# A change to a kernel

A Trainium2 kernel in Tile for eight cores. Each change is traced through the code before it is run; then its result is given, and at the end why.

## The inputs

From the reference program:

~~~python
D_MODEL = 4096
BATCH = 1
SEQ = 256
DEPTH = 1
MLA_HEADS = 16
Q_LORA_RANK = 1024
KV_LORA_RANK = 512
QK_NOPE_DIM = 128
QK_ROPE_DIM = 64
QK_HEAD_DIM = QK_NOPE_DIM + QK_ROPE_DIM
V_HEAD_DIM = 128
MLA_WIDTH = MLA_HEADS * V_HEAD_DIM
ROPE_THETA = 10000.0
Q_BLOCK = 128
DIL_GROUPS = ((128, 1), (512, 4), (2048, 16))
N_DIL_GROUPS = 3
DSWA_HEADS_PER_GROUP = 8
DSWA_HEADS = N_DIL_GROUPS * DSWA_HEADS_PER_GROUP
DSWA_HEAD_DIM = 128
DSWA_QKV_WIDTH = DSWA_HEADS * DSWA_HEAD_DIM
DSWA_WIDTH = DSWA_HEADS_PER_GROUP * DSWA_HEAD_DIM
REL_BUCKETS = 32
REL_MAX_DISTANCE = 1024
DEEPNORM_ALPHA = (2.0 * DEPTH) ** 0.25
DEEPNORM_BETA = (8.0 * DEPTH) ** -0.25
LN_EPS = 1e-5
RMS_EPS = 1e-6
NEG_INF = -1e30
IN_SPLITS = (
    Q_LORA_RANK,
    KV_LORA_RANK + QK_ROPE_DIM,
    DSWA_QKV_WIDTH,
    DSWA_QKV_WIDTH,
    DSWA_QKV_WIDTH,
    MLA_WIDTH,
    DSWA_WIDTH,
    D_MODEL,
    D_MODEL,
)
IN_WIDTH = sum(IN_SPLITS)
DSWA_V_START = IN_OFFSETS[3]
~~~

## The kernel

This version passes the check below.

~~~python
import math
import numpy as np
import ml_dtypes
from concourse import mybir, bass
BF = mybir.dt.bfloat16
F32 = mybir.dt.float32
ACT = mybir.ActivationFunctionType
ALU = mybir.AluOpType
AX = mybir.AxisListType
EN = mybir.EngineType
CORES = ("core_a", "core_b", "hbm")
GROUP = [list(range(8))]
ALPHA = 2.0 ** 0.25
S, D = 256, 4096
O_KV, O_DQ, O_DK, O_DV = 1024, 1600, 4672, 7744
O_GM, O_GD, O_RM, O_RD = 10816, 12864, 13888, 17984
def input_shard_spec():
    return {
        "x": (None, None, CORES),
        "emb_ln_g": (CORES,),
        "emb_ln_b": (CORES,),
        "w_q_b": (None, None, CORES),
        "w_kv_b": (None, None, CORES),
        "w_o_mla": (None, None, CORES),
        "w_o_dswa": (None, None, CORES),
        "w_out": (None, None, CORES),
        "rel_bias": (None, CORES),
        "ln_g": (None, CORES),
        "ln_b": (None, CORES),
    }
def _bias_select():
    rel = np.arange(-255, 256)
    n = np.abs(rel)
    nf = np.maximum(n, 1).astype(np.float32)
    large = 8 + (np.log(nf / np.float32(8)) / np.float32(math.log(1024 / 8)) * np.float32(8)).astype(np.int32)
    large = np.minimum(large, 15)
    bucket = np.where(rel > 0, 16, 0) + np.where(n < 8, n, large)
    m = np.zeros((35, 511), np.float32)
    m[bucket, np.arange(511)] = 1.0
    for g, (w, dil) in enumerate(((128, 1), (512, 4), (2048, 16))):
        half = w // (2 * dil)
        ok = (n % dil == 0) & (n // dil <= half)
        m[32 + g] = ~ok
    return m.astype(ml_dtypes.bfloat16)
def _group_select():
    m = np.zeros((3, 24), np.float32)
    for h in range(24):
        m[h // 8, h] = -1e30
    return m.astype(ml_dtypes.bfloat16)
def _rope_table():
    pos = np.arange(S, dtype=np.float32)
    inv = (1.0 / (np.float32(10000.0) ** (np.arange(0, 64, 2, dtype=np.float32) / np.float32(64)))).astype(np.float32)
    ang = (pos[:, None] * inv[None, :]).astype(np.float32)
    c, s = np.cos(ang).T, np.sin(ang).T
    cos = np.concatenate([c, c, c, c], 0)
    sin = np.concatenate([s, -s, s, -s], 0)
    return np.stack([cos, sin], 1).astype(np.float32)
def kernel(tc, ins, outs):
    nc = tc.nc
    pid = nc.partition_id()
    v, sc, te, gp, sy = nc.vector, nc.scalar, nc.tensor, nc.gpsimd, nc.sync
    out = outs[0][0]
    x = ins["x"][0]
    win = ins["w_in"][0]
    c_sel = nc.inline_tensor(_bias_select(), "bias_select")
    c_grp = nc.inline_tensor(_group_select(), "group_select")
    c_rope = nc.inline_tensor(_rope_table(), "rope_table")
    eye = np.eye(128, dtype=np.float32)
    c_id = nc.inline_tensor(np.concatenate([eye, eye[::-1]], 1).astype(ml_dtypes.bfloat16), "ident_flip")
    toe = nc.dram_tensor("toeplitz", [3, 511], BF)
    with tc.sbuf_pool(name="lay", bufs=1) as lay, \
            tc.sbuf_pool(name="one", bufs=1) as one, \
            tc.sbuf_pool(name="wp", bufs=7) as wp, \
            tc.sbuf_pool(name="tmp", bufs=2) as tmp, \
            tc.psum_pool(name="acc", bufs=4) as accp, \
            tc.psum_pool(name="att", bufs=2) as attp, \
            tc.psum_pool(name="tp", bufs=2) as tpp, \
            tc.manual_schedule(engines={EN.PE, EN.SP, EN.Activation, EN.DVE}):
        def T(shape, dt, name):
            return one.tile(shape, dt, name=name)
        def L(shape, dt, name, offset):
            return lay.tile(shape, dt, name=name, offset=offset)
        streams = iter(range(99))
        def gather(dst, src):
            with tc.collective(replica_groups=GROUP, shared_outs=[dst], sems=1, stream="s%d" % next(streams)) as cc:
                (r,) = cc.sems
                inc = cc.remote_dma_broadcast_einops(dst, src, remote_sem=r, repeat="R p f -> S p R f")
                cc.wait_inc(r, inc, acquire=[dst])
        def after(inst, other):
            tc.add_manual_dep(inst.ins, other.ins.name,
                              mybir.DependencyInfo(mybir.DependencyClass.Sync, mybir.DependencyReason.DATA),
                              reason="bandwidth")
        xo = L([128, 2, 512], BF, "xo", 66336)
        rows = T([8, 128], BF, "rows")
        rows2 = T([12, 128], BF, "rows2")
        ident_flip = T([128, 256], BF, "ident_flip")
        ident, flip = ident_flip[:, 0:128], ident_flip[:, 128:256]
        sy.dma_start(out=xo[:, 0, :], in_=x[0:128, :])
        sc.dma_start(out=xo[:, 1, :], in_=x[128:256, :])
        sc.dma_start(out=ident_flip[:], in_=c_id[:, :])
        sc.dma_start(out=rows[0:4, :], in_=ins["emb_ln_g"][:].rearrange("(a b) -> a b", b=128))
        sc.dma_start(out=rows[4:8, :], in_=ins["emb_ln_b"][:].rearrange("(a b) -> a b", b=128))
        wqk = L([128, 4, 1600], BF, "wqk", 0)
        for k in range(4):
            sy.dma_start(out=wqk[:, k, :], in_=win[bass.ds(pid * 512 + k * 128, 128), 0:1600])
        gp.dma_start(out=rows2[0:8, :], in_=ins["q_a_norm_g"][0].rearrange("(a b) -> a b", b=128))
        gp.dma_start(out=rows2[8:12, :], in_=ins["kv_a_norm_g"][0].rearrange("(a b) -> a b", b=128))
        sel = T([35, 511], BF, "sel")
        gp.dma_start(out=sel[:], in_=c_sel[:, :])
        hsel = T([35, 3], BF, "hsel")
        gp.dma_start(out=hsel[0:32, :], in_=ins["rel_bias"][:, :])
        gp.dma_start(out=hsel[32:35, :], in_=c_grp[:, bass.ds(pid * 3, 3)])
        def load_w(src, off, width, ks, kc, gates=()):
            res = []
            for i, k in enumerate(range(0, ks, kc)):
                t = wp.tile([128, kc, width], BF, name="w", tag="w")
                cols = src[k * 128:(k + kc) * 128, :] if off is None else src[k * 128:(k + kc) * 128, bass.ds(off, width)]
                d = sy.dma_start(out=t[:], in_=cols.rearrange("(k p) n -> p k n", p=128))
                for at, g in gates:
                    if at == i:
                        after(d, g)
                res.append(t)
            return lambda k: res[k // kc][:, k % kc, :]
        warm = T([128, 512], BF, "warm")
        v.memset(warm[:], 0.0)
        wact = T([128, 1], F32, "wact")
        sc.activation(wact[:], warm[:, 0:1], ACT.Exp)
        def warm_up(n):
            a = accp.tile([128, 512], F32, name="a", tag="acc")
            for _ in range(n):
                te.matmul(a[:], warm[:, 0:128], warm[:], start=True, stop=True)
        warm_up(9)
        stp = T([128, 2, 6], F32, "stp")
        for t in range(2):
            bn = v.bn_stats(stp[:, t, :], xo[:, t, :])
        stev = T([128, 8, 2, 6], F32, "stev")
        gather(stev[:].rearrange("p r t f -> p r (t f)"), stp[:].rearrange("p t f -> p (t f)"))
        nhalf = T([128, 2], F32, "nhalf")
        gp.memset(nhalf[:], -0.5)
        onesf = T([128, 128], F32, "onesf")
        gp.memset(onesf[:], 1.0)
        onesb = T([128, 1], BF, "onesb")
        gp.memset(onesb[:], 1.0)
        rs = L([128, 8, 442], F32, "rs", 12800)
        gp.memset(rs[:, :, 384:416], 0.0)
        gwb = T([128, 13, 2], F32, "gwb")
        gp.memset(gwb[:, 12, :], 0.0)
        gcol = T([128, 21], F32, "gcol")
        gp.memset(gcol[:, 20:21], 1.0)
        identf = T([128, 128], F32, "identf")
        gp.tensor_copy(identf[:], ident)
        prow = tpp.tile([128, 8], BF, name="prow", tag="tp")
        te.transpose(prow[:], rows[:], ident[0:8, 0:8])
        v.tensor_copy(gcol[:, 0:8], prow[:])
        xg = L([128, 2, 4, 258], BF, "xg", 62208)
        xg_ready = None
        gp.memset(xg[:, 1, :, 256:258], 0.0)
        for i in range(2):
            px = tpp.tile([128, 2, S], BF, name="px", tag="tp")
            for k in range(2):
                for t in range(2):
                    te.transpose(px[:, k, t * 128:(t + 1) * 128], xo[:, t, (2 * i + k) * 128:(2 * i + k + 1) * 128], ident)
            for k in range(2):
                sc.activation(xg[:, 0, 2 * i + k, 0:256], px[:, k, :], ACT.Copy, scale=gcol[:, 2 * i + k:2 * i + k + 1])
            for k in range(2):
                g = v.scalar_tensor_tensor(xg[:, 1, 2 * i + k, 0:256], px[:, k, :], gcol[:, 2 * i + k:2 * i + k + 1],
                                           xg[:, 0, 2 * i + k, 0:256], op0=ALU.mult, op1=ALU.subtract)
                xg_ready = xg_ready or g
        v.tensor_copy(xg[:, 0, :, 256], gcol[:, 0:4])
        v.tensor_copy(xg[:, 0, :, 257], gcol[:, 4:8])
        def bias_rows():
            pv = tpp.tile([3, 511], F32, name="pv", tag="tp")
            te.matmul(pv[:], hsel[:], sel[:], start=True, stop=True)
            vb = T([3, 511], BF, "vb")
            sc.copy(vb[:], pv[:])
            sc.dma_start(out=toe[:, :], in_=vb[:])
            prow = tpp.tile([128, 12], BF, name="prow", tag="tp")
            te.transpose(prow[:], rows2[:], ident[0:12, 0:12])
            v.tensor_copy(gcol[:, 8:20], prow[:])
        def qa_tiles(ms, hooks={}):
            accs = {m: accp.tile([128, 258], F32, name="a", tag="acc") for m in ms}
            for k in range(4):
                for m in ms:
                    mw = 128 if m < 12 else 64
                    for hl in range(2):
                        te.matmul(accs[m][0:mw, :], wqk[:, k, m * 128:m * 128 + mw], xg[:, hl, k, :],
                                  start=k == 0 and hl == 0, stop=k == 3 and hl == 1)
                if k in hooks:
                    hooks[k]()
            return accs
        def qa_evict(accs):
            for m, a in accs.items():
                mw = 128 if m < 12 else 64
                src = a[0:mw, 0:256].rearrange("p (s t) -> p s t", s=8)
                if m % 2 == 0:
                    d = v.tensor_copy(rs[0:mw, :, m * 32:(m + 1) * 32], src)
                    v.tensor_copy(gwb[0:mw, m, :], a[0:mw, 256:258])
                else:
                    sc.copy(rs[0:mw, :, m * 32:(m + 1) * 32], src)
                    sc.copy(gwb[0:mw, m, :], a[0:mw, 256:258])
            return d
        mv = T([128, 2, 2], F32, "mv")
        stc = T([128, 2, 8, 6], F32, "stc")
        rstd = T([128, 2], F32, "rstd")
        nmr = T([128, 2], F32, "nmr")
        hown = T([128, 2, 512], F32, "hown")
        hto = L([128, 4, S], BF, "hto", 70432)
        def h_transposed():
            v.tensor_copy(stc[:], stev[:].rearrange("p r t f -> p t r f"))
            for t in range(2):
                v.bn_aggr(mv[:, t, :], stc[:, t, :, :])
            v.tensor_scalar(rstd[:], mv[:, :, 1], 1e-5, None, op0=ALU.add)
            gp.tensor_tensor(rstd[:], rstd[:], nhalf[:], op=ALU.pow)
            v.scalar_tensor_tensor(nmr[:], mv[:, :, 0], -1.0, rstd[:], op0=ALU.mult, op1=ALU.mult)
            sc.activation(hown[:, 0, :], xo[:, 0, :], ACT.Identity, bias=nmr[:, 0:1], scale=rstd[:, 0:1])
            v.tensor_scalar(hown[:, 1, :], xo[:, 1, :], mv[:, 1, 0:1], rstd[:, 1:2], op0=ALU.subtract, op1=ALU.mult)
            for t in range(2):
                ph = tpp.tile([128, 4, 128], F32, name="ph", tag="tp")
                for k in range(4):
                    te.transpose(ph[:, k, :], hown[:, t, k * 128:(k + 1) * 128], identf[:])
                for k in range(4):
                    dst = hto[:, k, t * 128:(t + 1) * 128]
                    if t == 0:
                        v.tensor_scalar(dst, ph[:, k, :], gcol[:, k:k + 1], gcol[:, 4 + k:5 + k], op0=ALU.mult, op1=ALU.add)
                    else:
                        sc.activation(dst, ph[:, k, :], ACT.Identity, bias=gcol[:, 4 + k:5 + k], scale=gcol[:, k:k + 1])
        first = qa_tiles(range(4), {2: h_transposed})
        qa_evict(first)
        second = qa_tiles(range(4, 6))
        hT = L([128, 32, S], BF, "hT", 29056)
        gather(hT[:].rearrange("p (r k) f -> p r (k f)", k=4), hto[:].rearrange("p k f -> p (k f)"))
        bias_rows()
        last = qa_evict(second)
        w_dq = load_w(win, pid * 384 + O_DQ, 384, 32, 8, gates=((0, xg_ready), (2, last)))
        bias = T([128, 3, 2, S], BF, "bias")
        tap = toe[:, :]
        for t in range(2):
            src = bass.AP(tap.tensor, 128 - 128 * t, [[1, 128], [511, 3], [1, S]])
            sy.dma_start(out=bias[:, :, t, :], in_=src)
        rope = T([128, 2, S], F32, "rope")
        sy.dma_start(out=rope[:], in_=c_rope[:, :, :])
        w_dk = load_w(win, pid * 384 + O_DK, 384, 32, 8)
        qa_evict(qa_tiles(range(6, 8)))
        dgs = []
        for t in range(2):
            for col in (mv[:, t, 0:1], rstd[:, t:t + 1]):
                dgs.append(tmp.tile([128, 128], F32, name="dg", bufs=4))
                v.tensor_scalar(dgs[-1][:], ident, col, None, op0=ALU.mult)
        qa_evict(qa_tiles(range(8, 10)))
        pmr = attp.tile([128, 2, S], F32, name="pmr", tag="s")
        for t in range(2):
            for i in range(2):
                te.matmul(pmr[:, i, t * 128:(t + 1) * 128], onesf[:], dgs[2 * t + i][:], start=True, stop=True)
        qa_evict(qa_tiles(range(10, 12)))
        qa_evict(qa_tiles([12]))
        v.tensor_copy(rs[:, :, 416:442], gwb[:].rearrange("p m c -> p (m c)").unsqueeze(1).to_broadcast([128, 8, 26]))
        rcv = L([128, 8, 442], F32, "rcv", 45824)
        with tc.collective(replica_groups=GROUP, shared_outs=[rcv[:]], sems=1, stream="parts") as cc:
            (r,) = cc.sems
            inc = cc.remote_dma_broadcast_einops(rcv[:], rs[:], remote_sem=r, rearrange="R p S f -> S p R f")
            cc.wait_inc(r, inc, acquire=[rcv[:]])
        mr = T([128, 2, 32], F32, "mr")
        v.tensor_copy(mr[:], pmr[:, :, bass.ds(pid * 32, 32)])
        ropo = T([128, 2, 32], F32, "ropo")
        v.tensor_copy(ropo[:], rope[:, :, bass.ds(pid * 32, 32)])
        wqb = T([128, 8, 384], BF, "wqb")
        sy.dma_start(out=wqb[:], in_=ins["w_q_b"][0].rearrange("(k p) n -> p k n", p=128))
        wkvb = T([128, 4, 512], BF, "wkvb")
        sy.dma_start(out=wkvb[:], in_=ins["w_kv_b"][0].rearrange("(k p) n -> p k n", p=128))
        w_dv = load_w(win, pid * 384 + O_DV, 384, 32, 8)
        w_gm = load_w(win, pid * 256 + O_GM, 256, 32, 16)
        w_gd = load_w(win, pid * 128 + O_GD, 128, 32, 32)
        gbo = T([128, 2, 512], BF, "gbo")
        lngb = T([128, 2, 512], BF, "lngb")
        for i, (one_gb, last_gb) in enumerate((("emb_ln_g", "ln_g"), ("emb_ln_b", "ln_b"))):
            sy.dma_start(out=gbo[:, i, :], in_=ins[one_gb][:].partition_broadcast(128))
            sy.dma_start(out=lngb[:, i, :], in_=ins[last_gb][0].partition_broadcast(128))
        wom = L([128, 16, 512], BF, "wom", 0)
        sy.dma_start(out=wom[:], in_=ins["w_o_mla"][0].rearrange("(k p) n -> p k n", p=128))
        w_r = [[load_w(win, pid * 512 + O_RM, 256, 32, 16), load_w(win, pid * 512 + O_RD, 256, 32, 16)], None]
        def proj(w, cols, hooks={}):
            accs = [accp.tile([128, S], F32, name="a", tag="acc") for _ in cols]
            for c in range(4):
                for c0, a in zip(cols, accs):
                    for k in range(c * 8, c * 8 + 8):
                        te.matmul(a[:], w(k)[:, c0:c0 + 128], hT[:, k, :], start=k == 0, stop=k == 31)
                if c in hooks:
                    hooks[c]()
            return accs
        dqT = T([128, 3, S], BF, "dqT")
        dkT = T([128, 3, S], BF, "dkT")
        dvt = T([128, 2, 384], BF, "dvt")
        def tok(ap, n):
            return ap.unsqueeze(1).to_broadcast([128, n, 32])
        def feat(ap, n):
            return ap.unsqueeze(2).to_broadcast([128, n, 32])
        for j, a in enumerate(proj(w_dq, (0, 128, 256))):
            sc.activation(dqT[:, j, :], a[:], ACT.Copy, scale=128.0 ** -0.5)
        v.tensor_tensor(rcv[:, 0:4, :], rcv[:, 0:4, :], rcv[:, 4:8, :], op=ALU.add)
        v.tensor_tensor(rcv[:, 0:2, :], rcv[:, 0:2, :], rcv[:, 2:4, :], op=ALU.add)
        qk = T([128, 442], F32, "qk")
        v.tensor_tensor(qk[:], rcv[:, 0, :], rcv[:, 1, :], op=ALU.add)
        qk3 = qk[:, 0:416].rearrange("p (m t) -> p m t", t=32)
        gwr = qk[:, 416:442].rearrange("p (m c) -> p m c", c=2)
        u = T([128, 13, 32], F32, "u")
        v.tensor_tensor(u[:], tok(mr[:, 0, :], 13), feat(gwr[:, :, 0], 13), op=ALU.mult)
        v.tensor_tensor(u[:], qk3, u[:], op=ALU.subtract)
        v.tensor_tensor(u[:], u[:], tok(mr[:, 1, :], 13), op=ALU.mult)
        v.tensor_tensor(u[:], u[:], feat(gwr[:, :, 1], 13), op=ALU.add)
        sq = T([128, 12, 32], BF, "sq")
        sc.activation(sq[:], u[:, 0:12, :], ACT.Square)
        kt = T([64, 2, 32], F32, "kt")
        kpo = u[0:64, 12, :]
        v.tensor_tensor(kt[:, 0, :], kpo, ropo[0:64, 0, :], op=ALU.mult)
        v.tensor_tensor(kt[0:32, 1, :], u[32:64, 12, :], ropo[32:64, 1, :], op=ALU.mult)
        v.tensor_tensor(kt[32:64, 1, :], u[0:32, 12, :], ropo[0:32, 1, :], op=ALU.mult)
        v.tensor_tensor(u[0:64, 12, :], kt[:, 0, :], kt[:, 1, :], op=ALU.add)
        v.tensor_copy(u[64:128, 12, :], u[0:64, 12, :])
        v.tensor_tensor(u[:, 0:12, :], u[:, 0:12, :], feat(gcol[:, 8:20], 12), op=ALU.mult)
        rr = T([32, 2], F32, "rr")
        dr = T([32, 2, 32], F32, "dr")
        def sums():
            pss = tpp.tile([32, 2], F32, name="pss", tag="tp")
            for m in range(12):
                i = 0 if m < 8 else 1
                te.matmul(pss[:, i:i + 1], sq[:, m, :], onesb[:], start=m in (0, 8), stop=m in (7, 11))
            v.tensor_scalar(rr[:, 0:1], pss[:, 0:1], 1.0 / 1024, 1e-6, op0=ALU.mult, op1=ALU.add)
            v.tensor_scalar(rr[:, 1:2], pss[:, 1:2], 1.0 / 512, 1e-6, op0=ALU.mult, op1=ALU.add)
            gp.tensor_tensor(rr[:], rr[:], nhalf[0:32, :], op=ALU.pow)
            for i in range(2):
                v.tensor_scalar(dr[:, i, :], ident[0:32, 0:32], rr[:, i:i + 1], None, op0=ALU.mult)
        apk = T([128, 2, 13, 32], BF, "apk")
        aev = L([128, 8, 2, 13, 32], BF, "aev", 45824)
        def normed():
            pr = tpp.tile([128, 2, 32], F32, name="pr", tag="tp")
            te.matmul(pr[:], onesf[0:32, :], dr[:], start=True, stop=True)
            v.tensor_tensor(u[:, 0:8, :], u[:, 0:8, :], tok(pr[:, 0, :], 8), op=ALU.mult)
            v.tensor_tensor(u[:, 8:12, :], u[:, 8:12, :], tok(pr[:, 1, :], 4), op=ALU.mult)
            v.tensor_copy(apk[:, 0, :, :], u[:])
            v.tensor_tensor(apk[:, 1, :, :], u[:], apk[:, 0, :, :], op=ALU.subtract)
            gather(aev[:].rearrange("p r h m t -> p r (h m t)"), apk[:].rearrange("p h m t -> p (h m t)"))
        for j, a in enumerate(proj(w_dk, (0, 128, 256), {1: sums, 2: normed})):
            sc.copy(dkT[:, j, :], a[:])
        wpe = L([128, 8, 2, 64], BF, "wpe", 70432)
        sc.copy(wpe[:], wqb[:].rearrange("p k (h n) -> p k h n", h=2)[:, :, :, 128:192])
        opf = T([128, 3, 2, 66], F32, "opf")
        opk = opf[:].bitcast(BF)
        mds, ps, pts = {}, {}, {}
        def dil_s(j):
            s = attp.tile([128, 2, S], F32, name="s", tag="s")
            for t in range(2):
                te.matmul(s[:, t, :], dqT[:, j, t * 128:(t + 1) * 128], dkT[:, j, :], start=True, stop=False)
                te.matmul(s[:, t, :], flip, bias[:, j, t, :], start=False, stop=True)
            md = tmp.tile([128, 2, 2], F32, name="md", bufs=3)
            nm = tmp.tile([128, 2], F32, name="nm")
            v.reduce_max(md[:, :, 0], s[:], axis=AX.X)
            v.tensor_scalar(nm[:], md[:, :, 0], -1.0, None, op0=ALU.mult)
            p = tmp.tile([128, 2, S], BF, name="p")
            for t in range(2):
                sc.activation(p[:, t, :], s[:, t, :], ACT.Exp, bias=nm[:, t:t + 1], accum_out=md[:, t, 1:2])
            mds[j], ps[j] = md, p
        def transposed(j, scale=False):
            p = ps[j]
            pT = tpp.tile([128, 2, S], BF, name="pT", tag="tp")
            for t in range(2):
                for kt in range(2):
                    te.transpose(pT[:, kt, t * 128:(t + 1) * 128], p[:, t, kt * 128:(kt + 1) * 128], ident)
            pTs = tmp.tile([128, 2, S], BF, name="pTs", bufs=3)
            v.tensor_copy(pTs[:], pT[:])
            pts[j] = pTs
        def dil_o(j):
            rd = tmp.tile([128, 2], F32, name="rd")
            v.reciprocal(rd[:], mds[j][:, :, 1])
            o = attp.tile([128, 2, 128], F32, name="o", tag="s")
            for t in range(2):
                for kt in range(2):
                    te.matmul(o[:, t, :], pts[j][:, kt, t * 128:(t + 1) * 128], dvt[:, kt, j * 128:(j + 1) * 128],
                              start=kt == 0, stop=kt == 1)
            for t in range(2):
                v.tensor_scalar(opk[:, j, t, 0:128], o[:, t, :], rd[:, t:t + 1], None, op0=ALU.mult)
            v.tensor_copy(opf[:, j, :, 64:66], mds[j][:])
        dil_s(0)
        dil_s(1)
        accs = [accp.tile([128, 384], F32, name="a", tag="acc") for _ in range(2)]
        for c in range(4):
            for t in range(2):
                for k in range(c * 8, c * 8 + 8):
                    te.matmul(accs[t][:], hT[:, k, t * 128:(t + 1) * 128], w_dv(k), start=k == 0, stop=k == 31)
            if c == 0:
                transposed(0)
                transposed(1)
                dil_s(2)
            if c == 2:
                transposed(2)
        for t in range(2):
            sc.copy(dvt[:, t, :], accs[t][:])
        def split(hi, lo, src):
            sc.copy(hi, src)
            v.tensor_tensor(lo, src, hi, op=ALU.subtract)
        qn = L([128, 2, 2, S], BF, "qn", 62208)
        kn = L([128, 2, 2, S], BF, "kn", 64256)
        qpe = T([128, 2, S], BF, "qpe")
        vm = T([128, 2, 2, 128], BF, "vm")
        ta = L([128, 2, S], F32, "ta", 66336)
        def q_pe():
            a = accp.tile([128, S], F32, name="a", tag="acc")
            for k in range(8):
                for hl in range(2):
                    te.matmul(a[:], wpe[:, k, :, :].rearrange("p h n -> p (h n)"), aev[:, :, hl, k, :],
                              start=k == 0 and hl == 0, stop=k == 7 and hl == 1)
            return a
        def q_rope(a):
            v.tensor_tensor(ta[:, 0, :], a[:], rope[:, 0, :], op=ALU.mult)
            for b in range(4):
                o0, i0 = 32 * b, 32 * (b ^ 1)
                v.tensor_tensor(ta[o0:o0 + 32, 1, :], a[i0:i0 + 32, :], rope[i0:i0 + 32, 1, :], op=ALU.mult)
            v.tensor_tensor(ta[:, 0, :], ta[:, 0, :], ta[:, 1, :], op=ALU.add)
            split(qpe[:, 0, :], qpe[:, 1, :], ta[:, 0, :])
        def q_nope(h):
            a = accp.tile([128, S], F32, name="a", tag="acc")
            for k in range(8):
                for hl in range(2):
                    te.matmul(a[:], wqb[:, k, h * 192:h * 192 + 128], aev[:, :, hl, k, :],
                              start=k == 0 and hl == 0, stop=k == 7 and hl == 1)
            split(qn[:, h, 0, :], qn[:, h, 1, :], a[:])
        def k_nope(h):
            a = accp.tile([128, S], F32, name="a", tag="acc")
            for k in range(4):
                for hl in range(2):
                    te.matmul(a[:], wkvb[:, k, h * 256:h * 256 + 128], aev[:, :, hl, 8 + k, :],
                              start=k == 0 and hl == 0, stop=k == 3 and hl == 1)
            split(kn[:, h, 0, :], kn[:, h, 1, :], a[:])
        a = q_pe()
        for j in range(3):
            dil_o(j)
        q_rope(a)
        oev = L([128, 8, 3, 2, 66], F32, "oev", 16384)
        gather(oev[:].rearrange("p r a t f -> p r (a t f)"), opf[:].rearrange("p a t f -> p (a t f)"))
        ckh = L([128, 4, S], BF, "ckh", 68384)
        for k in range(4):
            sc.copy(ckh[:, k, :].rearrange("p (r t) -> p r t", t=32), aev[:, :, 0, 8 + k, :])
        q_nope(0)
        k_nope(0)
        q_nope(1)
        def mla_s(h):
            s = attp.tile([128, 2, S], F32, name="s", tag="s")
            for t in range(2):
                ts_ = slice(t * 128, (t + 1) * 128)
                p0 = slice(64 * h, 64 * h + 64)
                for i, (ql, kl) in enumerate(((0, 0), (0, 1), (1, 0))):
                    te.matmul(s[:, t, :], qn[:, h, ql, ts_], kn[:, h, kl, :], start=i == 0, stop=False)
                for i, (ql, kl) in enumerate(((0, 0), (0, 1), (1, 0))):
                    te.matmul(s[:, t, :], qpe[p0, ql, ts_], aev[p0, :, kl, 12, :], start=False, stop=i == 2)
            mx = tmp.tile([128, 2], F32, name="mx")
            v.reduce_max(mx[:], s[:], axis=AX.X)
            nm = tmp.tile([128, 2], F32, name="nm")
            v.tensor_scalar(nm[:], mx[:], -(192.0 ** -0.5), None, op0=ALU.mult)
            den = tmp.tile([128, 2], F32, name="den")
            p = tmp.tile([128, 2, S], BF, name="p")
            for t in range(2):
                sc.activation(p[:, t, :], s[:, t, :], ACT.Exp, bias=nm[:, t:t + 1], scale=192.0 ** -0.5,
                              accum_out=den[:, t:t + 1])
            rd = tmp.tile([128, 2], F32, name="rd")
            v.reciprocal(rd[:], den[:])
            for t in range(2):
                v.tensor_scalar(p[:, t, :], p[:, t, :], rd[:, t:t + 1], None, op0=ALU.mult)
            ps["m", h] = p
        sgm = T([128, 3, S], F32, "sgm")
        def gate(j, a):
            th = tmp.tile([128, S], F32, name="th", tag="f1", bufs=3)
            sc.activation(th[:], a[:], ACT.Tanh, scale=0.5)
            v.scalar_tensor_tensor(sgm[:, j, :], th[:], 1.0, a[:], op0=ALU.add, op1=ALU.mult)
        gam = T([128, 2, S], BF, "gam")
        def mla_o(h):
            o = attp.tile([128, S], F32, name="o", tag="s")
            for kt in range(2):
                te.matmul(o[:], vm[:, kt, h, :], pts["m", h][:, kt, :], start=kt == 0, stop=kt == 1)
            v.scalar_tensor_tensor(gam[:, h, :], sgm[:, h, :], 0.5, o[:], op0=ALU.mult, op1=ALU.mult)
        mla_s(0)
        k_nope(1)
        wv = wkvb[:].rearrange("p k (h n) -> p k h n", h=2)[:, :, :, 128:256]
        for t in range(2):
            a = accp.tile([128, 2, 128], F32, name="a", tag="acc")
            for k in range(4):
                te.matmul(a[:], ckh[:, k, t * 128:(t + 1) * 128], wv[:, k, :, :], start=k == 0, stop=k == 3)
            sc.copy(vm[:, t, :, :], a[:])
        mla_s(1)
        for j, a in enumerate(proj(w_gm, (0, 128), {1: lambda: transposed(("m", 0)), 2: lambda: transposed(("m", 1))})):
            gate(j, a)
        minef = T([128, 3, 2, 66], F32, "minef")
        mine = minef[:].bitcast(BF)
        oflat = oev[:].rearrange("p r a t f -> p (r a t f)")
        for g in range(3):
            v.tensor_copy(minef[:, g, :, :].rearrange("p t f -> p (t f)"), oflat[:, bass.ds(pid * 132 + g * 1056, 132)])
        wod = L([128, 8, 512], BF, "wod", 16384)
        sy.dma_start(out=wod[:], in_=ins["w_o_dswa"][0].rearrange("(k p) n -> p k n", p=128))
        w_r[1] = [load_w(win, pid * 512 + (O_RM + 256), 256, 32, 16), load_w(win, pid * 512 + (O_RD + 256), 256, 32, 16)]
        wo_r = ins["w_out"][0].rearrange("(r c p) n -> c p r n", c=4, p=128)
        w_out = []
        for c in range(4):
            t = wp.tile([128, 8, 512], BF, name="w", tag="w")
            sy.dma_start(out=t[:], in_=wo_r[c])
            w_out.append(t)
        gev = T([128, 8, 2, S], BF, "gev")
        def mla_out():
            mla_o(0)
            mla_o(1)
            gather(gev[:].rearrange("p r a f -> p r (a f)"), gam[:].rearrange("p a f -> p (a f)"))
        gate(2, proj(w_gd, (0,), {0: mla_out})[0])
        mden = minef[:, :, :, 64:66]
        M = T([128, 2], F32, "M")
        v.tensor_tensor(M[:], mden[:, 0, :, 0], mden[:, 1, :, 0], op=ALU.max)
        v.tensor_tensor(M[:], M[:], mden[:, 2, :, 0], op=ALU.max)
        eg = T([128, 3, 2], F32, "eg")
        for g in range(3):
            v.tensor_tensor(eg[:, g, :], mden[:, g, :, 0], M[:], op=ALU.subtract)
        sc.activation(eg[:], eg[:], ACT.Exp)
        v.tensor_tensor(eg[:], eg[:], mden[:, :, :, 1], op=ALU.mult)
        es = T([128, 2], F32, "es")
        v.reduce_sum(es[:], eg[:].rearrange("p g t -> p t g"), axis=AX.X)
        v.reciprocal(es[:], es[:])
        for g in range(3):
            v.tensor_tensor(eg[:, g, :], eg[:, g, :], es[:], op=ALU.mult)
        bm = T([128, 2, 128], F32, "bm")
        bmb = T([128, 2, 128], BF, "bmb")
        for t in range(2):
            v.tensor_scalar(bm[:, t, :], mine[:, 0, t, 0:128], eg[:, 0, t:t + 1], None, op0=ALU.mult)
            v.scalar_tensor_tensor(bm[:, t, :], mine[:, 1, t, 0:128], eg[:, 1, t:t + 1], bm[:, t, :],
                                   op0=ALU.mult, op1=ALU.add)
            v.scalar_tensor_tensor(bmb[:, t, :], mine[:, 2, t, 0:128], eg[:, 2, t:t + 1], bm[:, t, :],
                                   op0=ALU.mult, op1=ALU.add)
        for t in range(2):
            v.tensor_tensor(hown[:, t, :], hown[:, t, :], gbo[:, 0, :], op=ALU.mult)
            v.tensor_tensor(hown[:, t, :], hown[:, t, :], gbo[:, 1, :], op=ALU.add)
            v.tensor_scalar(hown[:, t, :], hown[:, t, :], ALPHA, None, op0=ALU.mult)
        rT = T([128, 8, S], BF, "rT")
        def merge_gate(i, cc, hooks={}):
            for j, a in enumerate(proj(w_r[cc][i], (0, 128), hooks)):
                sc.activation(rT[:, 4 * i + 2 * cc + j, :], a[:], ACT.Tanh, scale=0.5)
        mev = [L([128, 8, S], BF, "mev%d" % c, 45824 + 4096 * c) for c in range(4)]
        def y(c):
            am = accp.tile([128, S], F32, name="a", tag="acc")
            for k in range(16):
                te.matmul(am[:], wom[:, k, c * 128:(c + 1) * 128], gev[:, k // 2, k % 2, :], start=k == 0, stop=k == 15)
            ad = accp.tile([128, S], F32, name="a", tag="acc")
            for k in range(8):
                te.matmul(ad[:], wod[:, k, c * 128:(c + 1) * 128], dev[:, k, :], start=k == 0, stop=k == 7)
            m1 = tmp.tile([128, S], F32, name="m1", tag="f1", bufs=3)
            m2 = tmp.tile([128, S], F32, name="m2", tag="f1", bufs=3)
            mg = tmp.tile([128, S], BF, name="mg")
            v.scalar_tensor_tensor(m1[:], rT[:, c, :], 1.0, am[:], op0=ALU.add, op1=ALU.mult)
            v.scalar_tensor_tensor(m2[:], rT[:, 4 + c, :], 1.0, ad[:], op0=ALU.add, op1=ALU.mult)
            v.tensor_tensor(mg[:], m1[:], m2[:], op=ALU.add)
            gather(mev[c][:], mg[:])
        gad = T([128, S], BF, "gad")
        dev = T([128, 8, S], BF, "dev")
        def mixed():
            pb = tpp.tile([128, S], BF, name="pb", tag="tp")
            for t in range(2):
                te.transpose(pb[:, t * 128:(t + 1) * 128], bmb[:, t, :], ident)
            v.scalar_tensor_tensor(gad[:], sgm[:, 2, :], 0.5, pb[:], op0=ALU.mult, op1=ALU.mult)
            gather(dev[:], gad[:])
        merge_gate(0, 0, {1: mixed})
        merge_gate(1, 0)
        y(0)
        y(1)
        merge_gate(0, 1)
        merge_gate(1, 1)
        y(2)
        y(3)
        def w_out_mm(a, t, c):
            for rr in range(8):
                te.matmul(a[:], mev[c][:, rr, t * 128:(t + 1) * 128], w_out[c][:, rr, :],
                          start=c == 0 and rr == 0, stop=c == 3 and rr == 7)
        def finish(t, a):
            z = L([128, 512], F32, "z%d" % t, 2048 * t)
            v.scalar_tensor_tensor(z[:], a[:], 0.5, hown[:, t, :], op0=ALU.mult, op1=ALU.add)
            sz = tmp.tile([128, 6], F32, name="sz")
            v.bn_stats(sz[:], z[:])
            szev = tmp.tile([128, 8, 6], F32, name="szev")
            gather(szev[:], sz[:])
            mz = tmp.tile([128, 2], F32, name="mz")
            v.bn_aggr(mz[:], szev[:])
            rz = tmp.tile([128, 1], F32, name="rz")
            v.tensor_scalar(rz[:], mz[:, 1:2], 1e-5, None, op0=ALU.add)
            gp.tensor_tensor(rz[:], rz[:], nhalf[:, 0:1], op=ALU.pow)
            zn = L([128, 2, 256], BF, "zn%d" % t, 4096 + 1024 * t)
            for i in range(2):
                cs = slice(i * 256, (i + 1) * 256)
                v.scalar_tensor_tensor(z[:, cs], z[:, cs], mz[:, 0:1], lngb[:, 0, cs], op0=ALU.subtract, op1=ALU.mult)
                v.scalar_tensor_tensor(zn[:, i, :], z[:, cs], rz[:], lngb[:, 1, cs], op0=ALU.mult, op1=ALU.add)
                zev = L([128, 8, 256], BF, "zev%d%d" % (t, i), 29056 + 4096 * (2 * t + i))
                gather(zev[:], zn[:, i, :])
                (sy, sc)[i].dma_start(
                    out=out[t * 128:(t + 1) * 128, :].rearrange("p (r h f) -> h p r f", h=2, f=256)[i], in_=zev[:])
        a0 = accp.tile([128, 512], F32, name="a", tag="acc")
        a1 = accp.tile([128, 512], F32, name="a", tag="acc")
        for c in range(4):
            w_out_mm(a0, 0, c)
        finish(0, a0)
        for c in range(4):
            w_out_mm(a1, 1, c)
        finish(1, a1)
~~~

## The check

Each version is built for the chip and then run in the instruction-level simulator with its race detector on. The run must end, and the outputs must be finite and agree with the reference within bounds. A version can fail by a data race, a semaphore race, a deadlock, NaN or inf, wrong values, a read of memory that it has not written, or a refusal by the build. The simulator fills memory that was never written with NaN and refuses most reads of bytes that still belong to an earlier tile. Tile gives a tile its slot at its first write; tiles of one tag take their slots in the order in which the code first writes them, while other ready work may be reordered; a deadlock over slots is found when the kernel is built.

## Change 1, to the kernel above

~~~diff
--- before.py
+++ after.py
@@ -97,19 +97,14 @@
         ident, flip = ident_flip[:, 0:128], ident_flip[:, 128:256]
         sy.dma_start(out=xo[:, 0, :], in_=x[0:128, :])
         sc.dma_start(out=xo[:, 1, :], in_=x[128:256, :])
+        sc.dma_start(out=rows[0:4, :], in_=ins["emb_ln_g"][:].rearrange("(a b) -> a b", b=128))
         sc.dma_start(out=ident_flip[:], in_=c_id[:, :])
-        sc.dma_start(out=rows[0:4, :], in_=ins["emb_ln_g"][:].rearrange("(a b) -> a b", b=128))
         sc.dma_start(out=rows[4:8, :], in_=ins["emb_ln_b"][:].rearrange("(a b) -> a b", b=128))
         wqk = L([128, 4, 1600], BF, "wqk", 0)
-        for k in range(4):
-            sy.dma_start(out=wqk[:, k, :], in_=win[bass.ds(pid * 512 + k * 128, 128), 0:1600])
-        gp.dma_start(out=rows2[0:8, :], in_=ins["q_a_norm_g"][0].rearrange("(a b) -> a b", b=128))
-        gp.dma_start(out=rows2[8:12, :], in_=ins["kv_a_norm_g"][0].rearrange("(a b) -> a b", b=128))
-        sel = T([35, 511], BF, "sel")
-        gp.dma_start(out=sel[:], in_=c_sel[:, :])
-        hsel = T([35, 3], BF, "hsel")
-        gp.dma_start(out=hsel[0:32, :], in_=ins["rel_bias"][:, :])
-        gp.dma_start(out=hsel[32:35, :], in_=c_grp[:, bass.ds(pid * 3, 3)])
+        def load_wqk(k):
+            return sy.dma_start(out=wqk[:, k, :], in_=win[bass.ds(pid * 512 + k * 128, 128), 0:1600])
+        load_wqk(0)
+        load_wqk(1)
         def load_w(src, off, width, ks, kc, gates=()):
             res = []
             for i, k in enumerate(range(0, ks, kc)):
@@ -135,6 +130,8 @@
             bn = v.bn_stats(stp[:, t, :], xo[:, t, :])
         stev = T([128, 8, 2, 6], F32, "stev")
         gather(stev[:].rearrange("p r t f -> p r (t f)"), stp[:].rearrange("p t f -> p (t f)"))
+        after(load_wqk(2), bn)
+        load_wqk(3)
         nhalf = T([128, 2], F32, "nhalf")
         gp.memset(nhalf[:], -0.5)
         onesf = T([128, 128], F32, "onesf")
@@ -154,6 +151,8 @@
         v.tensor_copy(gcol[:, 0:8], prow[:])
         xg = L([128, 2, 4, 258], BF, "xg", 62208)
         xg_ready = None
+        v.tensor_copy(xg[:, 0, :, 256], gcol[:, 0:4])
+        v.tensor_copy(xg[:, 0, :, 257], gcol[:, 4:8])
         gp.memset(xg[:, 1, :, 256:258], 0.0)
         for i in range(2):
             px = tpp.tile([128, 2, S], BF, name="px", tag="tp")
@@ -166,8 +165,6 @@
                 g = v.scalar_tensor_tensor(xg[:, 1, 2 * i + k, 0:256], px[:, k, :], gcol[:, 2 * i + k:2 * i + k + 1],
                                            xg[:, 0, 2 * i + k, 0:256], op0=ALU.mult, op1=ALU.subtract)
                 xg_ready = xg_ready or g
-        v.tensor_copy(xg[:, 0, :, 256], gcol[:, 0:4])
-        v.tensor_copy(xg[:, 0, :, 257], gcol[:, 4:8])
         def bias_rows():
             pv = tpp.tile([3, 511], F32, name="pv", tag="tp")
             te.matmul(pv[:], hsel[:], sel[:], start=True, stop=True)
@@ -177,6 +174,22 @@
             prow = tpp.tile([128, 12], BF, name="prow", tag="tp")
             te.transpose(prow[:], rows2[:], ident[0:12, 0:12])
             v.tensor_copy(gcol[:, 8:20], prow[:])
+        dq_t = []
+        def load_dq(i):
+            dq_t.append(wp.tile([128, 8, 384], BF, name="w", tag="w"))
+            return sy.dma_start(out=dq_t[-1][:], in_=win[i * 1024:(i + 1) * 1024, bass.ds(pid * 384 + O_DQ, 384)]
+                                .rearrange("(k p) n -> p k n", p=128))
+        def w_dq(k):
+            return dq_t[k // 8][:, k % 8, :]
+        after(load_dq(0), xg_ready)
+        load_dq(1)
+        sel = T([35, 511], BF, "sel")
+        sy.dma_start(out=sel[:], in_=c_sel[:, :])
+        hsel = T([35, 3], BF, "hsel")
+        sy.dma_start(out=hsel[0:32, :], in_=ins["rel_bias"][:, :])
+        sy.dma_start(out=hsel[32:35, :], in_=c_grp[:, bass.ds(pid * 3, 3)])
+        sy.dma_start(out=rows2[0:8, :], in_=ins["q_a_norm_g"][0].rearrange("(a b) -> a b", b=128))
+        sy.dma_start(out=rows2[8:12, :], in_=ins["kv_a_norm_g"][0].rearrange("(a b) -> a b", b=128))
         def qa_tiles(ms, hooks={}):
             accs = {m: accp.tile([128, 258], F32, name="a", tag="acc") for m in ms}
             for k in range(4):
@@ -229,9 +242,11 @@
         second = qa_tiles(range(4, 6))
         hT = L([128, 32, S], BF, "hT", 29056)
         gather(hT[:].rearrange("p (r k) f -> p r (k f)", k=4), hto[:].rearrange("p k f -> p (k f)"))
+        last = qa_evict(second)
+        after(load_dq(2), last)
+        load_dq(3)
+        qa_evict(qa_tiles(range(6, 8)))
         bias_rows()
-        last = qa_evict(second)
-        w_dq = load_w(win, pid * 384 + O_DQ, 384, 32, 8, gates=((0, xg_ready), (2, last)))
         bias = T([128, 3, 2, S], BF, "bias")
         tap = toe[:, :]
         for t in range(2):
@@ -239,8 +254,6 @@
             sy.dma_start(out=bias[:, :, t, :], in_=src)
         rope = T([128, 2, S], F32, "rope")
         sy.dma_start(out=rope[:], in_=c_rope[:, :, :])
-        w_dk = load_w(win, pid * 384 + O_DK, 384, 32, 8)
-        qa_evict(qa_tiles(range(6, 8)))
         dgs = []
         for t in range(2):
             for col in (mv[:, t, 0:1], rstd[:, t:t + 1]):
@@ -253,12 +266,13 @@
                 te.matmul(pmr[:, i, t * 128:(t + 1) * 128], onesf[:], dgs[2 * t + i][:], start=True, stop=True)
         qa_evict(qa_tiles(range(10, 12)))
         qa_evict(qa_tiles([12]))
-        v.tensor_copy(rs[:, :, 416:442], gwb[:].rearrange("p m c -> p (m c)").unsqueeze(1).to_broadcast([128, 8, 26]))
+        whole = v.tensor_copy(rs[:, :, 416:442], gwb[:].rearrange("p m c -> p (m c)").unsqueeze(1).to_broadcast([128, 8, 26]))
         rcv = L([128, 8, 442], F32, "rcv", 45824)
         with tc.collective(replica_groups=GROUP, shared_outs=[rcv[:]], sems=1, stream="parts") as cc:
             (r,) = cc.sems
             inc = cc.remote_dma_broadcast_einops(rcv[:], rs[:], remote_sem=r, rearrange="R p S f -> S p R f")
             cc.wait_inc(r, inc, acquire=[rcv[:]])
+        w_dk = load_w(win, pid * 384 + O_DK, 384, 32, 8, gates=((0, whole),))
         mr = T([128, 2, 32], F32, "mr")
         v.tensor_copy(mr[:], pmr[:, :, bass.ds(pid * 32, 32)])
         ropo = T([128, 2, 32], F32, "ropo")
@@ -339,7 +353,7 @@
             v.tensor_copy(apk[:, 0, :, :], u[:])
             v.tensor_tensor(apk[:, 1, :, :], u[:], apk[:, 0, :, :], op=ALU.subtract)
             gather(aev[:].rearrange("p r h m t -> p r (h m t)"), apk[:].rearrange("p h m t -> p (h m t)"))
-        for j, a in enumerate(proj(w_dk, (0, 128, 256), {1: sums, 2: normed})):
+        for j, a in enumerate(proj(w_dk, (0, 128, 256), {0: sums, 1: normed})):
             sc.copy(dkT[:, j, :], a[:])
         wpe = L([128, 8, 2, 64], BF, "wpe", 70432)
         sc.copy(wpe[:], wqb[:].rearrange("p k (h n) -> p k h n", h=2)[:, :, :, 128:192])
@@ -476,7 +490,6 @@
             for kt in range(2):
                 te.matmul(o[:], vm[:, kt, h, :], pts["m", h][:, kt, :], start=kt == 0, stop=kt == 1)
             v.scalar_tensor_tensor(gam[:, h, :], sgm[:, h, :], 0.5, o[:], op0=ALU.mult, op1=ALU.mult)
-        mla_s(0)
         k_nope(1)
         wv = wkvb[:].rearrange("p k (h n) -> p k h n", h=2)[:, :, :, 128:256]
         for t in range(2):
@@ -484,6 +497,7 @@
             for k in range(4):
                 te.matmul(a[:], ckh[:, k, t * 128:(t + 1) * 128], wv[:, k, :, :], start=k == 0, stop=k == 3)
             sc.copy(vm[:, t, :, :], a[:])
+        mla_s(0)
         mla_s(1)
         for j, a in enumerate(proj(w_gm, (0, 128), {1: lambda: transposed(("m", 0)), 2: lambda: transposed(("m", 1))})):
             gate(j, a)
~~~

### Trace

1. The hunks in order.
 - Hunk 1: on `sc`, `rows[0:4]` is loaded before `ident_flip`. The four `wqk` loads become `load_wqk(k)`, with 0 and 1 issued here. Five `gp` loads (`rows2` twice, `sel`, `hsel` twice) go away.
 - Hunk 2: `load_wqk(2)`, gated on `bn`, and `load_wqk(3)` are issued after the statistics gather.
 - Hunks 3 and 4: the copies into `xg[:, 0, :, 256]` and `257` move ahead of the `px` loop.
 - Hunk 5: `load_dq` fills `dq_t` from tag "w" (7 slots). `dq` 0 (gated on `xg_ready`) and `dq` 1 are loaded, and the five small loads move onto `sy`.
 - Hunk 6: `dq` 2 and 3 come after `last`. `qa_tiles(range(6, 8))` precedes `bias_rows()`, which uses tag "tp".
 - Hunks 7 and 8: `w_dk` moves after the parts collective, gated on `whole`.
 - Hunk 9: the hooks become `{0: sums, 1: normed}`.
 - Hunks 10 and 11: `mla_s(0)` moves after the `vm` copies (tags "s", "acc", "p").

2. `rows` and `ident_flip`. The first reader of both is `te.transpose(prow[:], rows[:], ident[0:8, 0:8])`, which depends on all three DMAs by tile access. The issue order on `sc` therefore does not matter to correctness. `rows[0:4]` and `rows[4:8]` still cover all 8 rows.

3. `wqk`: is every slice written before it is read? `qa_tiles(range(4))` reads `wqk[:, k, ...]` at k=0, 1, 2, 3. The writers are `load_wqk(0)`, `(1)`, `(2)` and `(3)`, all earlier in code, each of 128 rows at `pid * 512 + k * 128`. Can the gate close a cycle? `wqk2` waits on `bn`, the t=1 `bn_stats`, which needs only `xo`, loaded first on `sy` and `sc`. DVE has only the `warm` memset ahead of it. Nothing on the way waits for SP beyond `xo[:, 0]`. `after` is defined above, and `bn` is bound by the loop.

4. `xg` columns. `v.tensor_copy(xg[:, 0, :, 256], gcol[:, 0:4])` now runs right after `v.tensor_copy(gcol[:, 0:8], prow[:])`. Both are on DVE, and the skill page on the Vector engine warns that adjacent DVE operations do not make a read-after-write safe without a semaphore. Here `gcol` is a Tile tile, the dependency is recorded, and Tile emits the wait. The `px` evictions write columns 0:256 and these copies write 256 and 257, so the bytes are disjoint. The `gp.memset` covers half 1 only. All 258 columns of both halves are written before `qa_tiles`.

5. The five small loads on SP. `hsel[0:32]` and `hsel[32:35]` cover its 35 rows, `sel` has 35 rows, and `rows2` is filled by 8 and 4 rows of 128. Is an SP issue legal? The Trainium skill's DMA page ties a cast to GpSimd, so the dtypes must match. `c_sel` and `c_grp` are built as bfloat16, matching the BF tiles. For `rel_bias`, `q_a_norm_g` and `kv_a_norm_g` the source dtype is not printed. `emb_ln_g` goes to a BF tile on `sc` and `ln_g` to one on `sy`, both queues without cast, so a bf16 parameter set is probable. A small doubt remains. `bass.ds(pid * 3, 3)` on SP is the same kind of dynamic DRAM slice as `win[bass.ds(pid * 512 ...)]`.

6. `dq` tiles: is the indexing equal to the old closure? For k=0, `dq_t[0][:, 0, :]`; for k=17, `dq_t[2][:, 1, :]`; for k=31, `dq_t[3][:, 7, :]`. Rows `i * 1024` to `(i + 1) * 1024` give 8 blocks of 128, and the columns start at `pid * 384 + O_DQ`. By the time `proj(w_dq, ...)` runs, the list holds four tiles. First writes in tag "w" come as dq0..dq3, dk0..dk3, dv0.., the same as allocation order.

7. SP order with its gates: xo0, wqk0, wqk1, wqk2 (bn), wqk3, dq0 (xg_ready), dq1, five small loads, dq2 (last), dq3, bias twice, rope, dk0 (whole). Does any gate need something behind it on SP?
 - `xg_ready` is the first DVE subtraction. It needs `px` and `gcol`, hence `xo`, `rows` and `ident`.
 - `last` is the DVE copy for m=4. It needs PE `second`, hence `wqk` 0..3 and, through DVE order, `h_transposed` with the statistics gather. That gather needs `stp` from all cores, which lies before any gate.
 - The bias loads read `toe`, written by `sc.dma_start(out=toe...)`, which needs `pv` from `hsel` and `sel`. Those precede dq2 on SP.
 - `whole` needs `gwb` and PE tiles up to m=12, none of which wait for rope, bias or `w_dk`.
 Every gate points backwards in the code.

8. Slots of tag "w". dq0..dq3 take 0..3 and dk0..dk2 take 4..6. dk3 is the eighth and needs dq0 released, after PE reads it at c=0 of `proj(w_dq)`. That read needs `hT` and dq0, both available without anything behind dk3. dv0 waits for dq1, dv1 for dq2, dv2 for dq3, dv3 for dk0, gm0 for dk1, gm1 for dk2 and gd for dk3. PE reads dk1 after `sums` now, since that hook follows c=0. `sums` needs `sq`, made from `u`, which needs `rcv`, `mr` and `ropo`. `ropo` needs `rope`, ahead of dk0 on SP. No cycle forms.

9. `bias_rows` later: tag "tp" order is prow, px, px, ph, ph, pv, prow, two slots. `pv` needs the first `ph` evicted, and `h_transposed` does that on DVE earlier. `gcol[:, 8:20]` is still written well before `feat(gcol[:, 8:20], 12)`. `bias` is first read in `dil_s(0)`. On Activation, the copy to `vb` stands after the m=7 eviction, whose matmuls precede `pv` on PE. Is `toe` ordered between the `sc` and `sy` queues? Those queues give no order, but the same handle `tap.tensor` is read after the write in code, and the dependency is Tile's to track. The new order removes no wait of its own.

10. Hooks 0 and 1. `sums` writes `pss` in a "tp" bank while three "acc" groups are open. With 4+2+2 pools of one bank each, the banks are separate. The two `pss` groups share a bank, but the second `start` comes after the first group's last matmul, so the PSUM page's bit clearing hurts no open sum. `normed` at c=1 reads `dr`, written in `sums` by DVE after `gp` pow, and a recorded dependency covers it. The gather into `aev` (45824, 13312 bytes) overlaps `rcv` on every core. `rcv` is last read by the `qk` add. On this core `apk` derives from `qk`; on the peers, readiness rests on `acquire=[dst]` with `shared_outs`, whatever the hook index. How the builder signals that is not printed.

11. `mla_s(0)` moved. It reads `qn[:, 0]`, `kn[:, 0]`, `qpe` and `aev`, all written before. `ps["m", 0]` is set before `transposed(("m", 0))` runs as a hook of `proj(w_gm)`. In "s" the order stays dil o's, m0, m1, then `mla_o`. In "p", m0 takes the slot of p1 and m1 that of p2, both already transposed. In "acc", `k_nope(1)` and the two `vm` tiles wait only on evictions earlier in code.

12. Weighing. No missing writer, slot cycle or bank clash was found. The riskiest new accesses are the small loads on SP, chiefly the norm gains and `rel_bias`, whose dtype is not shown; the bf16 loads of sibling parameters on `sc` and `sy` make them probable. The gated SP queue is closed by `sel` and `hsel` standing ahead of `after(load_dq(2), last)` and the bias loads. The forecast is a pass.

Verdict before the run: it passes the check (chance of passing: 87 in 100).

### Result

The version passed the check.

## Why change 1 passed

A near version produced NaN or inf:

~~~text
concourse.bass_interp.WorkerFailure: Worker process crashed during simulation: 1 (exit code 1), 2 (exit code 1), 3 (exit code 1), 4 (exit code 1), 5 (exit code 1), 6 (exit code 1), 7 (exit code 1), 8 (exit code 1)
Worker 1 raised bass_rust.NonfiniteError: toeplitz has 98304 nan elements, 100%
(The other workers' errors are in this exception's `raised`, and on stderr.)
~~~

From that version to this one:

~~~diff
--- before.py
+++ after.py
@@ -246,4 +246,6 @@
         after(load_dq(2), last)
         load_dq(3)
+        qa_evict(qa_tiles(range(6, 8)))
+        bias_rows()
         bias = T([128, 3, 2, S], BF, "bias")
         tap = toe[:, :]
@@ -253,6 +255,4 @@
         rope = T([128, 2, S], F32, "rope")
         sy.dma_start(out=rope[:], in_=c_rope[:, :, :])
-        qa_evict(qa_tiles(range(6, 8)))
-        bias_rows()
         dgs = []
         for t in range(2):
~~~

The change moves `bias_rows()` later, and the place it could most easily have broken is `toe`. That DRAM tensor is written only by `sc.dma_start(out=toe[:, :], in_=vb[:])` inside `bias_rows()`. It is read by the two `sy.dma_start(out=bias[:, :, t, :], in_=src)` loads on another queue.

The dependency follows code order: a read traced after the write waits for it, while a read traced first has no writer to wait for. In the passing version `qa_evict(qa_tiles(range(6, 8)))` and `bias_rows()` stand above `tap = toe[:, :]`, so both loads follow the write.

In the near version both lines stood below the `rope` load, after the reads. Its message, "toeplitz has 98304 nan elements, 100%", fits one such load: the pattern `[[1, 128], [511, 3], [1, S]]` names 128 × 3 × 256 = 98304 elements, all unwritten. The message gives the tensor and count; that a `bias` load is the reader follows from the code.

The ordering by trace order comes from Tile's tracking of accesses; the NaN fill comes from the check's description. The supply side also holds: `sel` and `hsel` are issued on `sy` before the gated `load_dq(2)` and the bias loads, so the `pv` matmul can run without anything behind them.

On a chip. No chip run of this version is shown, and a pass in the simulator leaves that open.

The trace in hindsight. The forecast was right. Step 9 decided it: `toe` "is read after the write in code", though the final ranking put operand dtypes first.

False details, none affecting the outcome:
- Step 2, "The first reader of both is" the `prow` transpose: `gp.tensor_copy(identf[:], ident)` reads `ident` earlier in code.
- Step 3, "DVE has only the `warm` memset ahead of it": the t=0 `bn_stats` also precedes the t=1 one, so two instructions do.
- Step 10, "on the peers, readiness rests on `acquire=[dst]` with `shared_outs`": `acquire=[dst]` makes this core's own later reads and writes of `aev` wait for the count, so it is not what lets a write into a peer's `aev` start.

The slot order, 13312 bytes for `aev` and the gate order recount correctly. Step 5 guessed at unprinted source dtypes; the pass settles that the build accepts those loads on `sy`. Step 10 left the peers' readiness for `aev` to unseen builder code; this run reported no race there.

To carry over. When a block that writes a DRAM scratch tensor is moved, check that it still stands in code before every load of that tensor: Tile makes a read wait only for a write traced before it, and an earlier read gets unwritten memory.
